# A change to a kernel

A Trainium2 kernel in Tile for eight cores. Each change is traced through the code before it is run; then its result is given, and at the end why.

## The inputs

From the reference program:

~~~python
D_MODEL = 1024
BATCH = 1
SEQ = 512
DEPTH = 1
MIX_WIDTH = D_MODEL
POOL_WIDTH = MIX_WIDTH // 2
POOL_WINDOWS = (2, 4, 8, 16)
POOL_GROUPS = len(POOL_WINDOWS)
POOL_CH = POOL_WIDTH // POOL_GROUPS
ATTN_WIDTH = MIX_WIDTH - POOL_WIDTH
HEAD_DIM = 64
ATTN_HEADS = ATTN_WIDTH // HEAD_DIM
IN_COLS = POOL_WIDTH + 3 * ATTN_WIDTH
BLOCK = 256
TOP_K_BLOCKS = 3
QCHUNK = 64
NUM_BUCKETS = 32
MAX_DISTANCE = 1024
D_FF = 4 * D_MODEL
PLE_DIM = 256
EPS = 1e-6
NEG = -1e30
kernel_name = "hybrid_pool_moba_layer"
_first_inputs = setup_float32
_drawn_inputs = setup_float32
def setup_float32(seed: int = 0) -> dict:
    key = jax.random.key(0)
    ks = jax.random.split(key, 16)
    f32 = jnp.float32
    nrm = lambda k, shape, fan: jax.random.normal(k, shape, f32) * (fan ** -0.5)
    gain = lambda k: 1.0 + 0.02 * jax.random.normal(k, (DEPTH, D_MODEL), f32)
    return {
        "x": jax.random.normal(ks[0], (BATCH, SEQ, D_MODEL), f32),
        "p": jax.random.normal(ks[1], (DEPTH, BATCH, SEQ, PLE_DIM), f32),
        "w_in": nrm(ks[2], (DEPTH, D_MODEL, IN_COLS), D_MODEL),
        "w_pool": nrm(ks[3], (DEPTH, POOL_GROUPS, POOL_CH, POOL_CH), POOL_CH),
        "pool_scale": 1.0 + 0.02 * jax.random.normal(ks[4], (DEPTH, POOL_WIDTH), f32),
        "w_out": nrm(ks[5], (DEPTH, MIX_WIDTH, D_MODEL), MIX_WIDTH),
        "rel_bias": 0.5 * jax.random.normal(ks[6], (NUM_BUCKETS, ATTN_HEADS), f32),
        "g_mix_pre": gain(ks[7]),
        "g_mix_post": gain(ks[8]),
        "g_mlp_pre": gain(ks[9]),
        "g_mlp_post": gain(ks[10]),
        "w_up": nrm(ks[11], (DEPTH, D_MODEL, D_FF), D_MODEL),
        "w_down": nrm(ks[12], (DEPTH, D_FF, D_MODEL), D_FF),
        "w_ple_proj": nrm(ks[13], (DEPTH, PLE_DIM, D_MODEL), PLE_DIM),
        "w_ple_gate": nrm(ks[14], (DEPTH, D_MODEL, D_MODEL), D_MODEL),
    }
def setup_float32(seed=0):
    import zlib
    import numpy as np
    out = dict(_first_inputs(seed))
    spreads = {}
    factors = {'pool_scale': 4.091,
     'g_mix_pre': 3.852,
     'g_mix_post': 4.154,
     'g_mlp_pre': 4.442,
     'g_mlp_post': 5.272}
    for name, (base, spread) in spreads.items():
        noise = np.random.default_rng([zlib.crc32(name.encode()), seed]).standard_normal(out[name].shape)
        drawn = base * np.exp(spread * noise) if base else spread * noise
        out[name] = __import__('jax').numpy.asarray(drawn.astype(out[name].dtype))
    for name, factor in factors.items():
        out[name] = (out[name] * factor).astype(out[name].dtype)
    return out
def setup_float32(seed=0):
    import zlib
    import numpy as np
    out = dict(_drawn_inputs(seed))
    spreads = {}
    factors = {'pool_scale': 2.805,
     'g_mix_post': 7.561,
     'g_mlp_pre': 24.722,
     'g_mlp_post': 41.384,
     'rel_bias': 4.977,
     'w_ple_gate': 21.648,
     'p': 5.963,
     'w_ple_proj': 5.944}
    for name, (base, spread) in spreads.items():
        noise = np.random.default_rng([zlib.crc32(name.encode()), seed]).standard_normal(out[name].shape)
        drawn = base * np.exp(spread * noise) if base else spread * noise
        out[name] = __import__('jax').numpy.asarray(drawn.astype(out[name].dtype))
    for name, factor in factors.items():
        out[name] = (out[name] * factor).astype(out[name].dtype)
    return out
def setup_inputs():
    return {k: jnp.asarray(v).astype(jnp.bfloat16) for k, v in setup_float32(0).items()}
~~~

## The kernel

This version passes the check below.

~~~python
import math
import numpy as np
import concourse.bass as bass
from concourse import mybir
F32 = mybir.dt.float32
BF = mybir.dt.bfloat16
ALU = mybir.AluOpType
ACTF = mybir.ActivationFunctionType
AX = mybir.AxisListType
GROUPS = [list(range(8))]
D, S, EPS = 1024, 512, 1e-6
NT = S // 128
BUCKET_START = list(range(16)) + [16, 21, 27, 35, 46, 59, 77, 99, 128, 166, 216, 280, 363, 470]
def input_shard_spec():
    r8 = ("core_a", "core_b", "hbm")
    return {
        "w_pool": (None, ("core_a", "core_b"), None, "hbm"),
        "pool_scale": (None, r8),
        "rel_bias": (None, r8),
        "w_up": (None, None, r8),
        "w_down": (None, r8, None),
    }
def _onehot():
    oh = np.zeros((33, 640), np.float32)
    for j in range(640):
        n = 511 - j
        if n < 0:
            oh[32, j] = 1.0
        else:
            oh[max(b for b, s in enumerate(BUCKET_START) if s <= n), j] = 1.0
    return oh
def _core_tables():
    t = np.zeros((8, 128, 384 + 64), np.float32)
    k, q = np.arange(128)[:, None], np.arange(128)[None, :]
    for c in range(8):
        w = (2, 4, 8, 16)[c // 2]
        inside = (k <= q) & (k > q - w)
        t[c, :, 0:128] = inside / np.minimum(q + 1, w) - (k == q)
        t[c, :, 128:256] = inside / w - (k == q)
        t[c, :, 256:384] = ((k - 128) > q - w) / w
        for a in range(2):
            for i in range(16):
                t[c, 16 * c + i, 384 + 32 * a + 16 * a + i] = 1.0
    return t
def _mats():
    m = np.zeros((128, 320), np.float32)
    m[:, 0:128] = np.eye(128)
    m[:, 128:256] = np.eye(128)[::-1]
    for a in range(2):
        for k in range(128):
            m[k, 256 + 32 * a + 16 * a + k % 16] = 1.0
    return m
def _block32():
    i = np.arange(128)
    return (i[:, None] % 32 == i[None, :] % 32).astype(np.float32)
NG = 2
TG = S // NG
NA = TG // 128
TO = 16 * NA
NQ = 4
QC = D // NQ
def kernel(tc, ins, outs):
    nc = tc.nc
    out = outs[0]
    pid = nc.partition_id()
    bfnp = mybir.dt.np(BF)
    c_onehot = nc.inline_tensor(_onehot().astype(bfnp), name="c_onehot")
    c_core = nc.inline_tensor(_core_tables().astype(bfnp), name="c_core")
    c_mats = nc.inline_tensor(_mats().astype(bfnp), name="c_mats")
    c_blk = nc.inline_tensor(_block32(), name="c_blk")
    x, w_in, w_out = ins["x"], ins["w_in"], ins["w_out"]
    with (
        tc.sbuf_pool(name="sb", bufs=1) as sb,
        tc.sbuf_pool(name="wk", bufs=4) as wk,
        tc.psum_pool(name="ps", bufs=8) as pp,
    ):
        def ps(shape, dt=F32):
            return pp.tile(shape, dt, tag="ps", name="ps")
        xs = [sb.tile([128, D], BF, name=f"x{i}") for i in range(NT)]
        w_raw = sb.tile([128, 8, 320], BF, name="w_raw")
        mats = sb.tile([128, 320], BF, name="mats")
        ident, flip = mats[:, 0:128], mats[:, 128:256]
        block32 = sb.tile([128, 128], F32, name="block32")
        core = sb.tile([128, 448], BF, name="core")
        onehot = sb.tile([33, 640], BF, name="onehot")
        relb = sb.tile([33, 1], BF, name="relb")
        gpre_r = sb.tile([8, 128], BF, name="gpre_r")
        gmlp_r = sb.tile([8, 128], BF, name="gmlp_r")
        pscale_b = sb.tile([64, 1], BF, name="pscale_b")
        w_pool = sb.tile([128, 64], BF, name="w_pool")
        w_o = sb.tile([128, 8, D], BF, name="w_o")
        w_up = sb.tile([128, 8, 512], BF, name="w_up")
        w_dn = sb.tile([128, 4, D], BF, name="w_dn")
        w_g = sb.tile([128, 8, D], BF, name="w_g")
        w_p = sb.tile([128, 2, D], BF, name="w_p")
        p_own = sb.tile([16, NT, 256], BF, name="p_own")
        gp = sb.tile([128, QC], BF, name="gp")
        gf = sb.tile([128, QC], BF, name="gf")
        biasT = sb.tile([128, 512], BF, name="biasT")
        vec = sb.tile([1, 640], BF, name="vec")
        def cols(c0, n):
            return w_in[0, :, bass.ds(c0, n)].rearrange("(k p) c -> p k c", p=128)
        warm = sb.tile([128, 512], BF, name="warm")
        nc.vector.memset(warm[:], 0.0)
        eps_t = sb.tile([128, 1], F32, name="eps_t")
        nc.vector.memset(eps_t[:], EPS)
        nc.vector.memset(relb[32:33, :], -1e30)
        nc.scalar.dma_start(out=gpre_r[:], in_=ins["g_mix_pre"][0, :].rearrange("(k p) -> k p", p=128))
        nc.scalar.dma_start(out=mats[:], in_=c_mats[:, :])
        nc.scalar.preload_act_table_set("natural_log_exp_and_others")
        mixin = [sb.tile([128, TG], BF, name=f"mixin{g}") for g in range(NG)]
        yT = [sb.tile([128, 8, NA, 16], BF, name=f"yT{g}") for g in range(NG)]
        hT = [[sb.tile([128, 128], BF, name=f"hT{g}{j}") for j in range(2)] for g in range(NG)]
        hall = [[sb.tile([128, NQ, NA, 8, 16], BF, name=f"hall{g}{j}") for j in range(2)] for g in range(NG)]
        f_part = [[[sb.tile([128, 512], BF, name=f"fp{g}{a}{c}") for c in range(2)] for a in range(NA)] for g in range(NG)]
        f_recv = [[[sb.tile([128, 512], BF, name=f"fr{g}{a}{c}") for c in range(2)] for a in range(NA)] for g in range(NG)]
        own = [sb.tile([128, QC], BF, name=f"own{g}") for g in range(NG)]
        every = [[sb.tile([128, NA, QC], BF, name=f"ev{g}{q}") for q in range(NQ)] for g in range(NG)]
        shared = [t[:] for g in range(NG) for t in (yT[g], *hall[g], *f_recv[g][0], *f_recv[g][1], *every[g])]
        with (
            tc.collective(replica_groups=GROUPS, shared_outs=shared, sems=NG * (1 + 2 + 2 * NA + NQ)) as cc,
            tc.manual_schedule(engines={mybir.EngineType.PE, mybir.EngineType.Pool, mybir.EngineType.SP}),
        ):
            sem = list(cc.sems)
            def send(dst, src, **kw):
                s_ = sem.pop(0)
                inc = cc.remote_dma_broadcast_einops(dst, src, remote_sem=s_, **kw)
                cc.wait_inc(s_, inc, acquire=[dst])
            def gated(load, *insts):
                for i in insts:
                    tc.add_manual_dep(
                        load.ins, i.ins.name,
                        mybir.DependencyInfo(mybir.DependencyClass.Sync, mybir.DependencyReason.DATA), reason="staged load",
                    )
            nc.sync.dma_start(out=xs[0][:], in_=x[0, 0:128, :])
            nc.gpsimd.dma_start(out=relb[0:32, :], in_=ins["rel_bias"][:, :])
            nc.sync.dma_start(out=onehot[:], in_=c_onehot[:, :])
            nc.sync.dma_start(out=w_raw[:, :, 0:64], in_=cols(512 + pid * 64, 64))
            nc.sync.dma_start(out=w_raw[:, :, 64:128], in_=cols(1024 + pid * 64, 64))
            nc.sync.dma_start(out=xs[1][:], in_=x[0, 128:256, :])
            nc.sync.dma_start(out=xs[2][:], in_=x[0, 256:384, :])
            nc.sync.dma_start(out=xs[3][:], in_=x[0, 384:512, :])
            nc.sync.dma_start(out=w_raw[:, :, 128:192], in_=cols(1536 + pid * 64, 64))
            nc.sync.dma_start(out=w_raw[:, :, 192:320], in_=cols((pid // 2) * 128, 128))
            nc.gpsimd.dma_start(out=core[:], in_=c_core[bass.ds(pid, 1), :, :].rearrange("a p c -> (a p) c"))
            nc.gpsimd.dma_start(out=w_pool[:], in_=ins["w_pool"][0, 0, :, :])
            nc.gpsimd.dma_start(out=pscale_b[:], in_=ins["pool_scale"][0, :].rearrange("(p a) -> p a", a=1))
            nc.gpsimd.dma_start(out=block32[:], in_=c_blk[:, :])
            def fill(n):
                w_ps = ps([128, 512])
                for _ in range(n):
                    nc.tensor.matmul(w_ps[:], lhsT=warm[:, 0:128], rhs=warm[:], start=True, stop=True)
            def col_gain(row, nm, dt):
                g_ps = ps([128, 8], BF)
                nc.tensor.transpose(g_ps[:], row[:], ident[0:8, 0:8])
                t = sb.tile([128, 8], dt, name=nm)
                nc.vector.tensor_copy(t[:], g_ps[:])
                return t
            xT = sb.tile([128, 8, S], BF, name="xT")
            ssq = sb.tile([128, NT], F32, name="ssq")
            lnv = sb.tile([128, NT], F32, name="lnv")
            rstd = sb.tile([128, NT], F32, name="rstd")
            qT = sb.tile([64, S], BF, name="qT")
            kT = sb.tile([64, S], BF, name="kT")
            qk = sb.tile([128, NT, 128], BF, name="qk")
            uv = sb.tile([128, NT, 192], BF, name="uv")
            w_s = sb.tile([128, 8, 320], BF, name="w_s")
            z_ps = [None] * NT
            tsl = [slice(128 * i, 128 * i + 128) for i in range(NT)]
            def x_transposed(i):
                xt_ps = ps([128, 8, 128], BF)
                for k in range(8):
                    nc.tensor.transpose(xt_ps[:, k, :], xs[i][:, 128 * k : 128 * k + 128], ident)
                nc.vector.tensor_copy(xT[:, :, tsl[i]], xt_ps[:])
                sq = wk.tile([128, D], BF, name="sq")
                nc.scalar.activation(sq[:], xs[i][:], ACTF.Square, accum_out=ssq[:, i : i + 1])
            def row_scales(i, j):
                nc.scalar.activation(lnv[:, i:j], ssq[:, i:j], ACTF.Ln, bias=eps_t[:], scale=1.0 / D)
                nc.scalar.activation(rstd[:, i:j], lnv[:, i:j], ACTF.Exp, scale=-0.5)
            def z_cols(i, a, b):
                z = ps([128, b - a])
                for k in range(8):
                    nc.tensor.matmul(z[:], lhsT=xT[:, k, tsl[i]], rhs=w_s[:, k, a:b], start=k == 0, stop=k == 7)
                return z
            def z_qk(i):
                z_ps[i] = z_cols(i, 0, 128)
            def qk_rows(i):
                nc.scalar.mul(qk[:, i, :], z_ps[i][:], rstd[:, i : i + 1])
            def z_uv(i):
                z = z_cols(i, 128, 320)
                nc.scalar.mul(uv[:, i, :], z[:], rstd[:, i : i + 1])
            def qk_transposed(i):
                t_ps = ps([128, 128], BF)
                nc.tensor.transpose(t_ps[:], qk[:, i, :], ident)
                nc.vector.tensor_scalar(qT[:, tsl[i]], t_ps[0:64, :], 0.125, None, ALU.mult)
                nc.scalar.copy(kT[:, tsl[i]], t_ps[64:128, :])
            prs = [None] * NT
            o_ps = [None] * NG
            def scores(i):
                n = 128 * (i + 1)
                s_ps = ps([128, n])
                nc.tensor.matmul(s_ps[:], lhsT=qT[:, tsl[i]], rhs=kT[:, 0:n], start=True, stop=False)
                nc.tensor.matmul(s_ps[:], lhsT=flip, rhs=biasT[:, 512 - n : 512], start=False, stop=True)
                nmax = wk.tile([128, 1], F32, name="nmax")
                nc.vector.tensor_reduce(nmax[:], s_ps[:], AX.X, ALU.max, negate=True)
                pr = wk.tile([128, 512], BF, name="pr")
                lsum = wk.tile([128, 1], F32, name="lsum")
                nc.scalar.activation(pr[:, 0:n], s_ps[:], ACTF.Exp, bias=nmax[:], accum_out=lsum[:])
                linv = wk.tile([128, 1], F32, name="linv")
                nc.vector.reciprocal(linv[:], lsum[:])
                nc.vector.tensor_scalar(pr[:, 0:n], pr[:, 0:n], linv[:], None, ALU.mult)
                prs[i] = pr
            fill(6)
            x_transposed(0)
            row_scales(0, 1)
            gpre = col_gain(gpre_r, "gpre", BF)
            for a, b in ((0, 512), (512, 640)):
                v_ps = ps([1, b - a])
                nc.tensor.matmul(v_ps[:], lhsT=relb[:], rhs=onehot[:, a:b], start=True, stop=True)
                nc.scalar.copy(vec[:, a:b], v_ps[:])
            va = vec[:]
            nc.sync.dma_start(
                out=biasT[:], in_=bass.AP(tensor=va.tensor, offset=va.offset, ap=[list(va.ap[0]), [1, 128], [1, 512]])
            )
            for a in range(2):
                nc.sync.dma_start(
                    out=w_o[64 * a : 64 * a + 64, :, :],
                    in_=w_out[0, 512 * a : 512 * a + 512, :].rearrange("(r c) n -> c r n", c=64),
                )
            for t, nm in ((gp, "g_mix_post"), (gf, "g_mlp_post")):
                src = ins[nm][0, :]
                nc.sync.dma_start(
                    out=t[:], in_=bass.AP(tensor=src.tensor, offset=0, ap=[[QC, NQ], [0, TO], [1, QC]])
                )
            nc.sync.dma_start(out=gmlp_r[:], in_=ins["g_mlp_pre"][0, :].rearrange("(k p) -> k p", p=128))
            nc.sync.dma_start(
                out=p_own[:],
                in_=ins["p"][0, 0, :, :].rearrange("(u s t) c -> s t u c", u=NT, s=8)[bass.ds(pid, 1)].rearrange(
                    "s t u c -> (s t) u c"
                ),
            )
            def big(t, nm, k0, k1):
                return nc.sync.dma_start(
                    out=t[:, k0:k1, :], in_=ins[nm][0, 128 * k0 : 128 * k1, :].rearrange("(k p) n -> p k n", p=128)
                )
            def w_scaled(eng, a, b):
                eng.tensor_tensor(
                    w_s[:, :, a:b], w_raw[:, :, a:b], gpre[:].unsqueeze(2).broadcast_to((128, 8, b - a)), ALU.mult
                )
            fill(3)
            w_scaled(nc.vector, 0, 128)
            fill(1)
            x_transposed(1)
            z_qk(0)
            qk_rows(0)
            x_transposed(2)
            fill(1)
            x_transposed(3)
            row_scales(1, 4)
            z_qk(1)
            qk_rows(1)
            qk_transposed(0)
            z_qk(2)
            qk_rows(2)
            z_qk(3)
            qk_rows(3)
            qk_transposed(1)
            scores(0)
            qk_transposed(2)
            qk_transposed(3)
            w_scaled(nc.gpsimd, 128, 192)
            w_scaled(nc.gpsimd, 192, 320)
            pscale = sb.tile([64, 1], F32, name="pscale")
            nc.gpsimd.tensor_copy(pscale[:], pscale_b[:])
            pTs = [None] * NT
            def p_transposed(i):
                pt_ps = ps([128, 4, 128], BF)
                for j in range(i + 1):
                    nc.tensor.transpose(pt_ps[:, j, :], prs[i][:, 128 * j : 128 * j + 128], ident)
                pT = wk.tile([128, 4, 128], BF, name="pT")
                nc.vector.tensor_copy(pT[:, 0 : i + 1, :], pt_ps[:, 0 : i + 1, :])
                pTs[i] = pT
            def values(i):
                g, c = divmod(128 * i, TG)
                if o_ps[g] is None:
                    o_ps[g] = ps([128, TG])
                for j in range(i + 1):
                    nc.tensor.matmul(
                        o_ps[g][64:128, c : c + 128], lhsT=uv[:, j, 0:64], rhs=pTs[i][:, j, :], start=j == 0, stop=j == i
                    )
            dTs = [None] * NG
            def pool_diff(g):
                d_ps = ps([128, TG])
                for i in range(g * NA, (g + 1) * NA):
                    c = 128 * i - TG * g
                    if i:
                        nc.tensor.matmul(
                            d_ps[:, c : c + 128], lhsT=uv[:, i - 1, 64:192], rhs=core[:, 256:384], start=True, stop=False
                        )
                    nc.tensor.matmul(
                        d_ps[:, c : c + 128], lhsT=uv[:, i, 64:192], rhs=core[:, 0:128] if i == 0 else core[:, 128:256],
                        start=i == 0, stop=True,
                    )
                dTs[g] = wk.tile([128, TG], BF, name="dT")
                nc.vector.tensor_copy(dTs[g][:], d_ps[:])
            def pool_proj(g):
                y_ps = ps([64, TG])
                nc.tensor.matmul(y_ps[:], lhsT=w_pool[:], rhs=dTs[g][:], start=True, stop=True)
                return nc.scalar.mul(mixin[g][0:64, :], y_ps[:], pscale[:])
            def exchange_mix(g):
                last = nc.vector.tensor_copy(mixin[g][64:128, :], o_ps[g][64:128, :])
                send(
                    yT[g][:], mixin[g][:].rearrange("p (a s t) -> p a s t", a=NA, s=8), rearrange="R p a S t -> S p R a t"
                )
                return last
            def quarter_mm(dst, lhs, rhs, n):
                for k in range(n):
                    for q in range(NQ):
                        nc.tensor.matmul(
                            dst[TO * q : TO * q + TO, :], lhsT=lhs(k), rhs=rhs(k, q), start=k == 0, stop=k == n - 1,
                            tile_position=(0, TO * q),
                        )
            def spread(col):
                t_ps = ps([128, 1])
                nc.tensor.matmul(t_ps[:], lhsT=block32, rhs=col[:], start=True, stop=True)
                return t_ps
            xo = [None] * NG
            mr = [None] * NG
            mx = [None] * NG
            s1 = [None] * NG
            h = [None] * NG
            nlc = [None] * NG
            cc2 = [None] * NG
            def x_own(g):
                o = ps([128, QC])
                quarter_mm(
                    o, lambda a: core[:, 384 + 32 * a : 416 + 32 * a],
                    lambda a, q: xs[NA * g + a][:, QC * q : QC * q + QC], NA,
                )
                xo[g] = sb.tile([128, QC], BF, name=f"xo{g}")
                nc.scalar.copy(xo[g][:], o[:])
            def proj(g):
                mx[g] = ps([128, QC])
                quarter_mm(
                    mx[g], lambda r: yT[g][:, r].rearrange("p a t -> p (a t)"),
                    lambda r, q: w_o[:, r, QC * q : QC * q + QC], 8,
                )
                sqs = wk.tile([128, QC], BF, name="sqs")
                s1[g] = wk.tile([128, 1], F32, name="s1")
                nc.scalar.activation(sqs[:], mx[g][:], ACTF.Square, accum_out=s1[g][:])
            def post_norm(g):
                ms = spread(s1[g])
                ln1 = wk.tile([128, 1], F32, name="ln1")
                r1 = wk.tile([128, 1], F32, name="r1")
                nc.scalar.activation(ln1[:], ms[:], ACTF.Ln, bias=eps_t[:], scale=1.0 / D)
                nc.scalar.activation(r1[:], ln1[:], ACTF.Exp, scale=-0.5)
                m = wk.tile([128, QC], F32, name="mr")
                nc.vector.scalar_tensor_tensor(m[:], mx[g][:], r1[:], gp[:], ALU.mult, ALU.mult)
                h[g] = sb.tile([128, QC], BF, name=f"h{g}")
                nc.vector.tensor_tensor(h[g][:], m[:], xo[g][:], ALU.add)
            s2 = [None] * NG
            def gather_h(g):
                for j in range(2):
                    t_ps = ps([128, 128], BF)
                    nc.tensor.transpose(t_ps[:], h[g][:, 128 * j : 128 * j + 128], ident)
                    last = nc.vector.tensor_tensor(
                        hT[g][j][:].rearrange("p (q m) -> p q m", q=NQ), t_ps[:].rearrange("p (q m) -> p q m", q=NQ),
                        gmlp[:, j::2].unsqueeze(2).broadcast_to((128, NQ, TO)), ALU.mult,
                    )
                    send(
                        hall[g][j][:].rearrange("p q a r t -> p (q a) r t"),
                        hT[g][j][:].rearrange("p (b t) -> p b t", t=16), repeat="R p b t -> S p b R t",
                    )
                sqs = wk.tile([128, QC], BF, name="sqs")
                s2[g] = wk.tile([128, 1], F32, name="s2")
                nc.scalar.activation(sqs[:], h[g][:], ACTF.Square, accum_out=s2[g][:])
                return last
            def mlp_scale(g):
                ms = spread(s2[g])
                lc = wk.tile([128, 1], F32, name="lc")
                nc.scalar.activation(lc[:], ms[:], ACTF.Ln, bias=eps_t[:], scale=1.0 / D)
                nlc[g] = sb.tile([128, 1], F32, name=f"nlc{g}")
                nc.vector.tensor_scalar(nlc[g][:], lc[:], -1.0, None, ALU.mult)
                cfac = wk.tile([128, 1], F32, name="cfac")
                nc.scalar.activation(cfac[:], lc[:], ACTF.Exp, scale=-1.0)
                nc.vector.tensor_scalar(cfac[:], cfac[:], 2.0**20 / math.sqrt(D), None, ALU.mult)
                cc2[g] = sb.tile([128, 1], F32, name=f"cc2{g}")
                nc.vector.tensor_tensor(cc2[g][:], cfac[:], cfac[:], ALU.mult)
            upT = [sb.tile([128, 4, TG], BF, name=f"upT{g}") for g in range(NG)]
            def mlp_up(g, a, between=None):
                u_ps = ps([128, 2, TG])
                for j in range(2):
                    if j and between:
                        between()
                    for q in range(NQ):
                        for e in range(2):
                            ht, dt = 2 * a + e, 2 * q + j
                            nc.tensor.matmul(
                                u_ps[:, e], lhsT=w_up[:, dt, 128 * ht : 128 * ht + 128],
                                rhs=hall[g][j][:, q].rearrange("p a r t -> p (a r t)"),
                                start=j == 0 and q == 0 and e == 0, stop=j == 1 and q == 3, skip_group_check=True,
                            )
                sqh = wk.tile([128, 512], BF, name="sqh")
                up_flat = u_ps[:].rearrange("p e t -> p (e t)")
                nc.scalar.activation(sqh[:], up_flat, ACTF.Square)
                nc.vector.scalar_tensor_tensor(
                    upT[g][:, 2 * a : 2 * a + 2, :].rearrange("p e t -> p (e t)"), up_flat, 0.0, sqh[:],
                    ALU.is_gt, ALU.mult,
                )
            def mlp_down(g, a, c):
                t_ps = ps([128, 512])
                for ht in range(4):
                    nc.tensor.matmul(
                        t_ps[:], lhsT=upT[g][:, ht, 128 * a : 128 * a + 128], rhs=w_dn[:, ht, 512 * c : 512 * c + 512],
                        start=ht == 0, stop=ht == 3,
                    )
                if c == 0:
                    nc.scalar.copy(f_part[g][a][c][:], t_ps[:])
                else:
                    nc.vector.tensor_copy(f_part[g][a][c][:], t_ps[:])
                send(f_recv[g][a][c][:], f_part[g][a][c][:], rearrange="R (S t) c -> S (R t) c", sizes=dict(S=8))
            f_ps = [None] * NG
            s3 = [None] * NG
            fg = [None] * NG
            gh = [None] * NG
            r3 = [None] * NG
            h2 = [None] * NG
            ple = [None] * NG
            def f_sum(g):
                sums = [ps([128, QC]) for _ in range(1 if g + 1 < NG else 2)]
                f_ps[g] = sums[-1]
                for f in sums:
                    quarter_mm(
                        f, lambda a: mats[:, 256 + 32 * a : 288 + 32 * a],
                        lambda a, q: f_recv[g][a][q // 2][:, QC * (q % 2) : QC * (q % 2) + QC], NA,
                    )
                fg[g] = wk.tile([128, QC], BF, name="fg")
                nc.vector.tensor_tensor(fg[g][:], sums[0][:], gf[:], ALU.mult)
                sqs = wk.tile([128, QC], BF, name="sqs")
                s3[g] = wk.tile([128, 1], F32, name="s3")
                nc.scalar.activation(sqs[:], f_ps[g][:], ACTF.Square, scale=2.0**-20, accum_out=s3[g][:])
            def transposed_rows(rows):
                t = wk.tile([128, 2, 128], BF, name="rowsT")
                t_ps = ps([128, 2, 128], BF)
                for j in range(2):
                    nc.tensor.transpose(t_ps[:, j, :], rows[:, 128 * j : 128 * j + 128], ident)
                nc.vector.tensor_copy(t[:], t_ps[:])
                return t
            def gate_mm(t):
                o = ps([128, QC])
                quarter_mm(
                    o, lambda k: t[:, k % 2, TO * (k // 2) : TO * (k // 2) + TO],
                    lambda k, q: w_g[:, k, QC * q : QC * q + QC], 8,
                )
                return o
            def gate_h(g, t):
                o = gate_mm(t)
                gh[g] = sb.tile([128, QC], F32, name=f"gh{g}")
                nc.scalar.copy(gh[g][:], o[:])
            def f_norm(g):
                ms = spread(s3[g])
                ln3 = wk.tile([128, 1], F32, name="ln3")
                r3[g] = wk.tile([128, 1], F32, name="r3")
                nc.scalar.activation(ln3[:], ms[:], ACTF.Ln, bias=eps_t[:], scale=cc2[g][:])
                nc.scalar.activation(r3[g][:], ln3[:], ACTF.Exp, bias=nlc[g][:], scale=-0.5)
            def residual(g):
                h2[g] = wk.tile([128, QC], BF, name="h2")
                nc.vector.scalar_tensor_tensor(h2[g][:], fg[g][:], r3[g][:], h[g][:], ALU.mult, ALU.add)
            def finish(g, gt):
                sg = wk.tile([128, QC], F32, name="sg")
                sgb = wk.tile([128, QC], BF, name="sgb")
                if g + 1 < NG:
                    low = wk.tile([128, QC], F32, name="low")
                    nc.vector.tensor_scalar(low[:], gt[:], 0.0, None, ALU.min)
                    nc.vector.scalar_tensor_tensor(sg[:], low[:], 2.0, gt[:], ALU.mult, ALU.subtract)
                    nc.scalar.activation(sg[:], sg[:], ACTF.Exp)
                    nc.scalar.activation(sg[:], sg[:], ACTF.Ln, bias=1.0)
                    nc.vector.tensor_tensor(sg[:], low[:], sg[:], ALU.subtract)
                    nc.scalar.activation(sgb[:], sg[:], ACTF.Exp)
                else:
                    nc.scalar.activation(sgb[:], gt[:], ACTF.Sigmoid)
                gpv = wk.tile([128, QC], BF, name="gpv")
                nc.vector.tensor_tensor(gpv[:], sgb[:], ple[g][:], ALU.mult)
                nc.vector.tensor_tensor(own[g][:], gpv[:], h2[g][:], ALU.add)
            def gather_out(g):
                for q in range(NQ):
                    send(
                        every[g][q][:], own[g][TO * q : TO * q + TO, :],
                        repeat="R (a t) c -> S (R t) a c", sizes=dict(a=NA),
                    )
                    eng = nc.sync if q % 2 else nc.scalar
                    eng.dma_start(
                        out=out[0, TG * g : TG * g + TG, QC * q : QC * q + QC].rearrange("(a p) n -> p a n", p=128),
                        in_=every[g][q][:],
                    )
            pTo = sb.tile([128, 2, NT * 16], BF, name="pTo")
            def p_rows_transposed():
                pt_ps = ps([128, 2, NT, 16], BF)
                for k in range(2):
                    for u in range(NT):
                        nc.tensor.transpose(
                            pt_ps[:, k, u, :], p_own[:, u, 128 * k : 128 * k + 128], ident[0:16, 0:16]
                        )
                nc.vector.tensor_copy(pTo[:], pt_ps[:].rearrange("p k u t -> p k (u t)"))
            def ple_proj():
                for g in range(NG):
                    ple_ps = ps([128, QC])
                    quarter_mm(
                        ple_ps, lambda k: pTo[:, k, TO * g : TO * g + TO], lambda k, q: w_p[:, k, QC * q : QC * q + QC], 2
                    )
                    ple[g] = sb.tile([128, QC], BF, name=f"ple{g}")
                    nc.scalar.copy(ple[g][:], ple_ps[:])
            scores(1)
            scores(2)
            z_uv(0)
            z_uv(1)
            scores(3)
            p_transposed(0)
            p_transposed(1)
            pool_diff(0)
            values(0)
            values(1)
            pool_proj(0)
            gate_up = exchange_mix(0)
            gated(big(w_up, "w_up", 0, 4), gate_up)
            big(w_up, "w_up", 4, 8)
            z_uv(2)
            z_uv(3)
            p_transposed(2)
            x_own(0)
            x_own(1)
            gmlp = col_gain(gmlp_r, "gmlp", BF)
            proj(0)
            p_transposed(3)
            values(2)
            pool_diff(1)
            post_norm(0)
            values(3)
            pool_proj(1)
            gate_dn = exchange_mix(1)
            gated(big(w_dn, "w_down", 0, 2), gate_dn)
            p_rows_transposed()
            gate_p = gather_h(0)
            gated(big(w_dn, "w_down", 2, 4), gate_p)
            fill(2)
            proj(1)
            mlp_scale(0)
            post_norm(1)
            fill(3)
            def second():
                gate_g = gather_h(1)
                gated(big(w_p, "w_ple_proj", 0, 2), gate_g)
                big(w_g, "w_ple_gate", 0, 4)
                big(w_g, "w_ple_gate", 4, 8)
            mlp_up(0, 0, second)
            mlp_scale(1)
            mlp_up(0, 1)
            mlp_up(1, 0)
            for a in range(NA):
                for c in range(2):
                    mlp_down(0, a, c)
            hTr = transposed_rows(h[1])
            mlp_up(1, 1)
            f_sum(0)
            ple_proj()
            f_norm(0)
            residual(0)
            mlp_down(1, 0, 0)
            mlp_down(1, 0, 1)
            h2T = transposed_rows(h2[0])
            mlp_down(1, 1, 0)
            finish(0, gate_mm(h2T))
            mlp_down(1, 1, 1)
            gather_out(0)
            gate_h(1, hTr)
            fill(2)
            f_sum(1)
            fgT = transposed_rows(fg[1])
            f_norm(1)
            gt_ps = gate_mm(fgT)
            gt = wk.tile([128, QC], F32, name="gt")
            nc.vector.scalar_tensor_tensor(gt[:], gt_ps[:], r3[1][:], gh[1][:], ALU.mult, ALU.add)
            residual(1)
            finish(1, gt)
            gather_out(1)
~~~

## The check

Each version is built for the chip and then run in the instruction-level simulator with its race detector on. The run must end, and the outputs must be finite and agree with the reference within bounds. A version can fail by a data race, a semaphore race, a deadlock, NaN or inf, wrong values, a read of memory that it has not written, or a refusal by the build. The simulator fills memory that was never written with NaN and refuses most reads of bytes that still belong to an earlier tile. Tile gives a tile its slot at its first write; tiles of one tag take their slots in the order in which the code first writes them, while other ready work may be reordered; a deadlock over slots is found when the kernel is built.

## Change 1, to the kernel above

~~~diff
--- before.py
+++ after.py
@@ -173,7 +173,12 @@
                     nc.tensor.transpose(xt_ps[:, k, :], xs[i][:, 128 * k : 128 * k + 128], ident)
                 nc.vector.tensor_copy(xT[:, :, tsl[i]], xt_ps[:])
                 sq = wk.tile([128, D], BF, name="sq")
-                nc.scalar.activation(sq[:], xs[i][:], ACTF.Square, accum_out=ssq[:, i : i + 1])
+                if i == 2:
+                    nc.gpsimd.scalar_tensor_tensor(
+                        sq[:], xs[i][:], 1.0, xs[i][:], ALU.mult, ALU.mult, accum_out=ssq[:, i : i + 1]
+                    )
+                else:
+                    nc.scalar.activation(sq[:], xs[i][:], ACTF.Square, accum_out=ssq[:, i : i + 1])
             def row_scales(i, j):
                 nc.scalar.activation(lnv[:, i:j], ssq[:, i:j], ACTF.Ln, bias=eps_t[:], scale=1.0 / D)
                 nc.scalar.activation(rstd[:, i:j], lnv[:, i:j], ACTF.Exp, scale=-0.5)
@@ -435,10 +440,10 @@
                         lambda a, q: f_recv[g][a][q // 2][:, QC * (q % 2) : QC * (q % 2) + QC], NA,
                     )
                 fg[g] = wk.tile([128, QC], BF, name="fg")
-                nc.vector.tensor_tensor(fg[g][:], sums[0][:], gf[:], ALU.mult)
                 sqs = wk.tile([128, QC], BF, name="sqs")
                 s3[g] = wk.tile([128, 1], F32, name="s3")
                 nc.scalar.activation(sqs[:], f_ps[g][:], ACTF.Square, scale=2.0**-20, accum_out=s3[g][:])
+                nc.vector.tensor_tensor(fg[g][:], sums[0][:], gf[:], ALU.mult)
             def transposed_rows(rows):
                 t = wk.tile([128, 2, 128], BF, name="rowsT")
                 t_ps = ps([128, 2, 128], BF)
@@ -514,7 +519,6 @@
             scores(2)
             z_uv(0)
             z_uv(1)
-            scores(3)
             p_transposed(0)
             p_transposed(1)
             pool_diff(0)
@@ -524,29 +528,30 @@
             gate_up = exchange_mix(0)
             gated(big(w_up, "w_up", 0, 4), gate_up)
             big(w_up, "w_up", 4, 8)
+            big(w_dn, "w_down", 0, 2)
+            scores(3)
+            x_own(0)
             z_uv(2)
             z_uv(3)
             p_transposed(2)
-            x_own(0)
+            proj(0)
             x_own(1)
-            gmlp = col_gain(gmlp_r, "gmlp", BF)
-            proj(0)
             p_transposed(3)
+            post_norm(0)
             values(2)
             pool_diff(1)
-            post_norm(0)
             values(3)
             pool_proj(1)
-            gate_dn = exchange_mix(1)
-            gated(big(w_dn, "w_down", 0, 2), gate_dn)
-            p_rows_transposed()
+            exchange_mix(1)
+            gmlp = col_gain(gmlp_r, "gmlp", BF)
             gate_p = gather_h(0)
             gated(big(w_dn, "w_down", 2, 4), gate_p)
-            fill(2)
+            p_rows_transposed()
+            fill(1)
             proj(1)
             mlp_scale(0)
             post_norm(1)
-            fill(3)
+            fill(2)
             def second():
                 gate_g = gather_h(1)
                 gated(big(w_p, "w_ple_proj", 0, 2), gate_g)
@@ -556,13 +561,15 @@
             mlp_scale(1)
             mlp_up(0, 1)
             mlp_up(1, 0)
-            for a in range(NA):
-                for c in range(2):
-                    mlp_down(0, a, c)
+            mlp_down(0, 0, 0)
+            ple_proj()
+            mlp_down(0, 0, 1)
+            mlp_down(0, 1, 0)
+            mlp_down(0, 1, 1)
             hTr = transposed_rows(h[1])
             mlp_up(1, 1)
             f_sum(0)
-            ple_proj()
+            gate_h(1, hTr)
             f_norm(0)
             residual(0)
             mlp_down(1, 0, 0)
@@ -572,8 +579,7 @@
             finish(0, gate_mm(h2T))
             mlp_down(1, 1, 1)
             gather_out(0)
-            gate_h(1, hTr)
-            fill(2)
+            fill(6)
             f_sum(1)
             fgT = transposed_rows(fg[1])
             f_norm(1)
~~~

### Trace

1. Hunks in order.
 - `x_transposed`: for `i == 2` the sum of squares moves from ScalarE to GpSimd. Touches `sq` (tag of 4), `xs[2]`, `ssq[:, 2:3]`.
 - `f_sum`: the `fg` multiply follows the Square. Touches `sums`, `fg`, `sqs`, `s3`.
 - `scores(3)` moves from before `p_transposed(0)` to after `exchange_mix(0)`. Touches tag `ps`, `prs[3]`.
 - After `exchange_mix(0)`: `big(w_dn, "w_down", 0, 2)` loses its gate; `x_own(0)`, `proj(0)`, `post_norm(0)` come earlier; `gmlp` and `p_rows_transposed` come later; fills shrink.
 - `ple_proj()` moves between the first two `mlp_down` calls; the loop over `a, c` is unrolled.
 - `gate_h(1, hTr)` moves before `f_norm(0)`; `fill(2)` becomes `fill(6)`.

2. GpSimd operands. The instruction reads `xs[2]` twice (SBUF, bf16, [128,1024]), writes `sq` (SBUF, bf16) and `ssq[:, 2:3]` (SBUF, F32, [128,1]). None is in PSUM, which is the hard rule the Trainium skill's PSUM page gives for GpSimd. All start at partition 0, at aligned addresses. The accumulated output is F32, so it is no low-precision sum. Is an accumulator output accepted with `scalar_tensor_tensor` on GpSimd? The skill speaks of accumulator outputs for VectorE and ScalarE; for GpSimd it does not say. This stays open as a build risk.

3. Value of that sum. `(x * 1.0) * x` is the square, and a sum along the free dimension gives the same F32 number as `ACTF.Square` with `accum_out`. If the accumulator combined by `op1` (a product) instead of a sum, row tile 2 would get a wrong `rstd`. The printed lines do not define this, so a second small risk stays open.

4. Order around that sum. Writer of `xs[2]`: `nc.sync.dma_start(out=xs[2][:], ...)`, before the call in code. Reader of `ssq[:, 2:3]`: `row_scales(1, 4)`, which reads columns 1 to 3 after `x_transposed(3)`. Tile records both accesses and places the semaphore between Pool and ScalarE. Neighbours on Pool: earlier come the DMA issues for `relb`, `core`, `w_pool`, `pscale_b`, `block32`; later come `w_scaled(nc.gpsimd, 128, 192)` and the 192:320 part. They touch `w_raw`, `gpre` and `w_s`, none written by the sum. Does a different Q7 core's output get read? Each partition's result stays in its own partition and the next reader is ScalarE, so no.

5. Can Pool's fixed order form a cycle? The sum needs only the `xs[2]` load, which SP issues without a gate. ScalarE then finishes `row_scales(1, 4)`, `qk_rows(1)` frees its bank, and PE goes on. Nothing before the sum on Pool waits for PE. No cycle.

6. Tag `sq`: four tiles for four slots, first written in the order i = 0, 1, 2, 3, once by Pool. No rotation is needed.

7. `f_sum`. For g = 0 there is one PSUM tile, read by ScalarE and then by VectorE. Both read one bank; simultaneous reads would collide, but Tile serializes a same-bank pair within a tensor. For g = 1, `sums[0]` feeds `fg` and `sums[1]` feeds the Square: separate banks. `f_norm` reads `s3`, `residual` reads `fg`; both are written within `f_sum`. Values are unchanged.

8. `scores(3)`. It needs `qT`, `kT`, `biasT`, all written before. Its `pr` is the fourth tile of four. First reader: `p_transposed(3)`, which comes after `proj(0)` and `x_own(1)`, hence after `scores(3)`. `p_transposed(0)`, `(1)` and `(2)` use `prs[0..2]` only. `values(3)` follows `p_transposed(3)`. Closed.

9. PSUM slots, eight one-bank tiles, PE in code order. Which tiles need later PE work before release? `o_ps[0]` opens in `values(0)` and closes in `values(1)`, with no other new tile between; `pool_proj(0)` follows. Then `scores(3)`, `x_own(0)`, two `z_uv` and `p_transposed(2)` each open a tile whose reader depends on earlier work only. `proj(0)` opens `mx[0]`, held until `post_norm(0)` has its `spread` bank; between them are `x_own(1)` and `p_transposed(3)`. That is at most four at once. `o_ps[1]` is held through `pool_diff(1)`, `values(3)`, `pool_proj(1)`: three. Later `mx[1]` is held over `mlp_scale(0)`'s bank; `u_ps` is held over the two banks of `gather_h(1)`. `f_sum(1)` takes two. None nears eight.

10. Cross-core order. `proj(0)` now precedes `values(2)` on PE, and it waits for the exchange-0 rows of all cores. Each core's `exchange_mix(0)` depends on `values(1)` and `pool_proj(0)`, both before `proj(0)`. Thus every core sends exchange 0 without needing exchange 1. Even with the wait placed on Pool the order is acyclic.

11. Semaphore list. Sends pop in the order mix 0, mix 1, `gather_h(0)` twice, `gather_h(1)` twice, eight `mlp_down`, eight `gather_out`: 22, against `NG * (1 + 2 + 2 * NA + NQ)` = 2 × 11 = 22. All cores share the order, and each semaphore serves one send.

12. Ungated load. `big(w_dn, "w_down", 0, 2)` writes `w_dn[:, 0:2]`, first read in `mlp_down`, later in code. `w_dn` is a one-use `sb` tile, so the lost gate protected no bytes; its purpose was staging. `gate_dn` has no remaining user, and `gate_p` is still assigned before the second half.

13. Moved reads. `gmlp` is written by `col_gain` after `exchange_mix(1)` and first read in `gather_h(0)`, the next line. `post_norm(0)` reads `xo[0]` from `x_own(0)`, `mx[0]`, `s1[0]`, `gp`: all earlier. `post_norm(1)` has `xo[1]`. `pTo` is written by `p_rows_transposed()` before `ple_proj()`.

14. `ple_proj()` after `mlp_down(0, 0, 0)` reads `w_p`, loaded in `second()`, which ran inside `mlp_up(0, 0, second)`. That load waits for `gather_h(1)`'s multiply, whose PE transposes precede `ple_proj` on PE. `ple[0]` exists before `finish(0, ...)`.

15. `gate_h(1, hTr)` reads `hTr`, made just before `mlp_up(1, 1)`, and `w_g`, loaded in `second()`. Tag `rowsT` gets `hTr`, `h2T`, `fgT`: three of four. `gh[1]` is an `sb` tile read near the end. The DMA for `w_g` waits on nothing after it on PE.

16. Fills write a fresh `ps` tile that nobody reads; `fill(6)` is six complete matmuls with `start=True, stop=True`, as legal as one. No space grows.

17. Weighing. Ordering, slots, semaphores and first reads all close. What remains is step 2 (the accumulator output on GpSimd may be refused by the build) ahead of step 3 (its reduction may not be a sum). Neither is shown by a printed line. The riskiest new access is Pool's write of `ssq[:, 2:3]`, closed by Tile's tracked dependency to `lnv[:, i:j], ssq[:, i:j]` in `row_scales(1, 4)`. The forecast is a pass, with a refusal as the main alternative.

Verdict before the run: it passes the check (chance of passing: 70 in 100).

### Result

The version was refused by the build.

~~~text
ValueError: I-286: Engine Pool is invalid for TensorScalarPtr instruction. Must be DVE. A scalar_tensor_tensor runs only on the Vector engine (DVE), and the compiler refuses the program. Use nc.vector.scalar_tensor_tensor
~~~

## Trying a fix

The message I-286 says that scalar_tensor_tensor, a TensorScalarPtr instruction, runs only on the Vector engine (DVE) and is invalid on Pool. The changed `x_transposed` issues `nc.gpsimd.scalar_tensor_tensor` for `i == 2`, so the build refuses it. The instruction form itself is refused on Pool; step 2 of the trace left open only its accumulator output. The other printed uses, in `post_norm`, `mlp_up`, `residual`, `finish` and for `gt`, are on `nc.vector`. A repair must put the sum of squares of `xs[2]` into `ssq[:, 2:3]` with legal instructions. `w_scaled` already multiplies on Pool with `tensor_tensor`, and `scores` reduces on VectorE with `tensor_reduce`. This pair keeps the squares on Pool and names addition explicitly, which also closes the doubt of step 3.

~~~diff
--- before.py
+++ after.py
@@ -175,7 +175,6 @@
                 sq = wk.tile([128, D], BF, name="sq")
                 if i == 2:
-                    nc.gpsimd.scalar_tensor_tensor(
-                        sq[:], xs[i][:], 1.0, xs[i][:], ALU.mult, ALU.mult, accum_out=ssq[:, i : i + 1]
-                    )
+                    nc.gpsimd.tensor_tensor(sq[:], xs[i][:], xs[i][:], ALU.mult)
+                    nc.vector.tensor_reduce(ssq[:, i : i + 1], sq[:], AX.X, ALU.add)
                 else:
                     nc.scalar.activation(sq[:], xs[i][:], ACTF.Square, accum_out=ssq[:, i : i + 1])
~~~

Pool now runs only an elementwise multiply, and VectorE reduces along the free dimension into F32. Tile orders multiply, reduction and `row_scales(1, 4)`; Pool waits only for `xs[2]`, so no cycle arises. `sq` still has four tiles for four slots. Each square is rounded to bf16 before the sum, a small relative error in one of four row tiles. The main remaining risk is a fault in the moved lines that the refusal hid. Chance of passing: 86 in 100.

The patched version passed the check.

The run confirms that the patch cures the fault: no `scalar_tensor_tensor` is left on Pool, and the values agree within the bounds; the patched version was not run on a chip. The squares of tile 2 stay on Pool, but their sum moves to VectorE and is taken over bf16 squares, so the single fused instruction is given up. No other printed place needs mending. No run tested the reordering hunks alone.

## Why change 1 failed

The rule that decides the case is the message's: for `scalar_tensor_tensor` the opcode fixes the engine, whatever the operands and their memories. No arithmetic, shape or order of events enters. Before the change ScalarE computed this sum for all four row tiles with `ACTF.Square` and `accum_out`, and the compute that the kernel put on Pool was `tensor_tensor` and `tensor_copy`, which the build accepts there.

On a chip. The build refuses this version, so no program exists and nothing reaches a chip.

The trace in hindsight. Step 2 went wrong. It tested memory, dtype, alignment and start partition, then narrowed the open question to "Is an accumulator output accepted with `scalar_tensor_tensor` on GpSimd?". That assumed that the instruction itself exists on Pool. The printed code gave a hint: each existing `scalar_tensor_tensor` is issued on `nc.vector`, while the passing kernel's compute on Pool is `tensor_tensor` and `tensor_copy`. A hint is not the rule; the message states the rule.

Step 17 did rank a refusal at this line as the main alternative, yet forecast a pass.

What steps 3 to 6 say of the Pool sum's value and order concerns an instruction that was never built. Step 10's "`proj(0)` now precedes `values(2)` on PE" is true of the order, but the "now" wrongly makes it new: it already did in the kernel before the change, where `proj(0)`, `p_transposed(3)` and `values(2)` stand in that order. Step 11's 22 sends recount correctly: 2 + 4 + 8 + 8.

The patched version keeps every other hunk of the change and passed, so the refusal hid no second fault that the check can see.

To carry over. When a change moves an instruction to another engine, first check that this very opcode is allowed on that engine, before its operands. A `scalar_tensor_tensor` belongs on `nc.vector`, never on `nc.gpsimd`.
